# A change to a kernel

A Trainium2 kernel in Tile. Each change is traced through the code before it is run; then its result is given, and at the end why.

## The inputs

From the reference program:

~~~python
D_MODEL = 1024
BATCH = 1
SEQ = 1024
DEPTH = 1
HEAD_DIM = 64
N_Q_HEADS = 8
N_KV_HEADS = 2
Q_PER_KV = N_Q_HEADS // N_KV_HEADS
ATTN_WIDTH = N_Q_HEADS * HEAD_DIM
KV_WIDTH = N_KV_HEADS * HEAD_DIM
WINDOW = 128
BLOCK = 128
N_BUCKETS = 32
MAX_DISTANCE = 128
SSM_HEAD_DIM = 64
SSM_HEADS = 8
SSM_GROUPS = 2
HEADS_PER_GROUP = SSM_HEADS // SSM_GROUPS
SSM_WIDTH = SSM_HEADS * SSM_HEAD_DIM
D_STATE = 128
CONV_K = 4
CHUNK = 128
XBC_WIDTH = SSM_WIDTH + 2 * SSM_GROUPS * D_STATE
MIX_WIDTH = ATTN_WIDTH + SSM_WIDTH
IN_WIDTH = ATTN_WIDTH + 2 * KV_WIDTH + SSM_WIDTH + XBC_WIDTH + SSM_HEADS
D_FF = -(-8 * D_MODEL // (3 * 256)) * 256
EPS = 1e-6
kernel_name = "hymba_swa_sink_ssd_adaln_block"
_first_inputs = setup_inputs
_narrow_inputs = setup_inputs
~~~

The reference program's inputs, by name, type and shape:

~~~text
x: float32 [1, 1024, 1024]
c: float32 [1, 1024]
ada_w: float32 [1, 1024, 6144]
ada_b: float32 [1, 6144]
norm1: float32 [1, 1024]
w_in: float32 [1, 1024, 2312]
conv_w: float32 [1, 4, 1024]
conv_b: float32 [1, 1024]
dt_bias: float32 [1, 8]
A_log: float32 [1, 8]
D_skip: float32 [1, 8]
sinks: float32 [1, 8]
attn_out_norm: float32 [1, 512]
ssm_out_norm: float32 [1, 512]
w_o: float32 [1, 1024, 1024]
norm2: float32 [1, 1024]
w_gate_up: float32 [1, 1024, 5632]
w_down: float32 [1, 2816, 1024]
rel_bias: float32 [32, 8]
final_norm: float32 [1024]
~~~

## The kernel

This version passes the check below. Lines that stand in the diff are not repeated here, as marked.

~~~python
from contextlib import ExitStack
import concourse.bass as bass
import concourse.tile as tile
from concourse import mybir
from concourse._compat import with_exitstack
F32 = mybir.dt.float32
F32R = mybir.dt.float32r
AF = mybir.ActivationFunctionType
ALU = mybir.AluOpType
AX = mybir.AxisListType
PSUM = bass.MemoryType.PSUM
DRAM = bass.MemoryType.DRAM
P = 128
D = 1024
KT = 8
NF = 22
# ... lines 17 to 27 stand in the diff
    nc = tc.nc
    PS = ctx.enter_context(tc.tile_pool(name="ps", bufs=4, space=PSUM))
    DR = ctx.enter_context(tc.tile_pool(name="dr", bufs=1, space=DRAM))
    p_main = ctx.enter_context(tc.tile_pool(name="p_main", bufs=1))
    FR = p_main.tile([P, FR_N], F32R, name="FR")
    FP = p_main.tile([P, FP_N], F32, name="FP")
    def view(t, kb, shape):
        o, n = int(kb * 256), 1
        for d in shape:
            n *= d
        v = t[:, o:o + n]
        if len(shape) == 2:
            v = v.rearrange("p (a b) -> p a b", a=shape[0])
        elif len(shape) == 3:
            v = v.rearrange("p (a b c) -> p a b c", a=shape[0], b=shape[1])
        return v
    class Ring:
        def __init__(self, slots):
            self.slots, self.i = slots, 0
        def __call__(self, shape):
            t, kb = self.slots[self.i % len(self.slots)]
            self.i += 1
            return view(t, kb, shape)
    def ring_at(t, kb, size, n):
        return Ring([(t, kb + size * i) for i in range(n)])
    def dma(out, in_):
        tc.keep_in_program_order(nc.sync.dma_start(out, in_))
    def mm_bank(name):
        return PS.tile([P, 512], F32, tag="mm", bufs=4, name=name)
    def sm_bank(name):
        return PS.tile([P, 512], F32, tag="sm", bufs=4, name=name)
    def sub(out, a, b):
        nc.vector.tensor_tensor(out=out, in0=a, in1=b, op=ALU.subtract)
    def mul(out, a, b):
        nc.vector.tensor_tensor(out=out, in0=a, in1=b, op=ALU.mult)
    def add(out, a, b):
        nc.vector.tensor_tensor(out=out, in0=a, in1=b, op=ALU.add)
    def split(h, l, raw):
        nc.scalar.copy(h, raw)
        sub(l, raw, h.bitcast(F32))
    def mm3(ps, lh, ll, rh, rl, first, last):
        nc.tensor.matmul(ps, lhsT=lh, rhs=rh, start=first, stop=False)
        nc.tensor.matmul(ps, lhsT=lh, rhs=rl, start=False, stop=False)
        nc.tensor.matmul(ps, lhsT=ll, rhs=rh, start=False, stop=last)
    off = [0]
    def M(n):
        off[0] += n
        assert off[0] <= FP_MISC
        return FP[:, off[0] - n:off[0]]
    rings = {}
    def ring(shape, tag, bufs):
        n = 1
        for d in shape:
            n *= d
        if tag not in rings:
            rings[tag] = [[M(n) for _ in range(bufs)], 0]
        r = rings[tag]
        r[1] += 1
        ap = r[0][(r[1] - 1) % bufs]
        return ap if len(shape) == 1 else ap.rearrange("p (a b) -> p a b", a=shape[0])
    p_f1 = ExitStack()
    FA = p_f1.enter_context(tc.tile_pool(name="p_f1a", bufs=1)).tile([P, FA_N], F32, name="FA")
    p_w = tc.tile_pool(name="p_w", bufs=1)
    WV = p_w.__enter__().tile([P, 4 * 1296], F32R, name="WV")
    raw_ring = ring_at(FP, FP_MISC / 256, 4, 3)
    ws_ring = ring_at(FR, 80, 8, 3)
# ... lines 94 to 109 stand in the diff
    def rstd_of(ss, n, name, count):
        r = ring([count], f"rstd{count}", 4)
        nc.vector.tensor_scalar(out=r, in0=ss, scalar1=1.0 / n, scalar2=EPS, op0=ALU.mult, op1=ALU.add)
        nc.gpsimd.tensor_tensor(out=r, in0=r, in1=mhalf[:, 0:count], op=ALU.pow)
        return r
    def load_norm_x(t):
        xt = xa_t[t]
        dma(xt, x[t * P:(t + 1) * P, :])
        return xt
    def norm_rows(xt, name):
        ss = ring([1], "ss1", 4)
        nc.scalar.activation(sq_full, xt, AF.Square, accum_out=ss)
        r = rstd_of(ss, D, "r_" + name, 1)
        nc.vector.tensor_scalar(out=xt, in0=xt, scalar1=r, scalar2=None, op0=ALU.mult)
    xa = [load_norm_x(t) for t in range(4)]
    ps = sm_bank("ps_prm")
    nc.tensor.transpose(ps[:, 0:120], prm_r, ident[0:120, 0:120])
    pt = M(120)
    nc.vector.tensor_copy(pt, ps[:, 0:120])
    cond = M(8)
    th8 = M(8)
    nc.scalar.activation(th8, pt[:, C_C:C_C + 8], AF.Tanh, scale=0.5)
    nc.vector.scalar_tensor_tensor(out=cond, in0=th8, scalar=1.0, in1=pt[:, C_C:C_C + 8], op0=ALU.add, op1=ALU.mult)
    nc.vector.tensor_scalar(out=cond, in0=cond, scalar1=0.5, scalar2=None, op0=ALU.mult)
    nc.vector.tensor_scalar(out=bcb[:, 16:24], in0=bcb[:, 16:24], scalar1=0.5, scalar2=None, op0=ALU.mult)
# ... lines 135 to 143 stand in the diff
    g1 = M(8)
    def gemv_cols(accs, sh, g, kt, norm_col, sec, banks):
        ps = banks(f"ps_gv{sec}_{kt}")
        nc.tensor.matmul(ps[:, 0:1], lhsT=accs[0], rhs=ones[:, 0:1], start=True, stop=True)
        nc.tensor.matmul(ps[:, 1:2], lhsT=accs[1], rhs=ones[:, 0:1], start=True, stop=True)
        cb = C_ADAB + 8 * sec + kt
        add(sh[:, kt:kt + 1], ps[:, 0:1], pt[:, cb:cb + 1])
        nc.vector.scalar_tensor_tensor(out=g[:, kt:kt + 1], in0=ps[:, 1:2], scalar=1.0, in1=pt[:, cb + 8:cb + 9], op0=ALU.add, op1=ALU.add)
        mul(g[:, kt:kt + 1], g[:, kt:kt + 1], pt[:, norm_col + kt:norm_col + kt + 1])
    def h_tile(h, xts, kt, sh, g, name, banks):
        ps = banks("ps_" + name)
        for i in range(4):
# ... lines 156 to 162 stand in the diff
        n = 1
        for d in shape:
            n *= d
        raw = raw_ring(shape)
        hl = ws_ring([2, n])
        h, l = hl[:, 0], hl[:, 1]
        if len(shape) == 2:
            h, l = (v.rearrange("p (a b) -> p a b", a=shape[0]) for v in (h, l))
        return raw, h, l
    def load_w(src, shape):
        raw, h, l = wtiles(shape)
        dma(raw, src)
        split(h, l, raw)
        return h, l
    acc5 = [sm_bank(f"qk0_{f}") for f in range(4)] + [mm_bank("qk0_4")]
    hts = [[], []]
# ... lines 179 to 192 stand in the diff
        for f in range(5):
            mm3(acc5[f], wh[:, f * P:(f + 1) * P], wl[:, f * P:(f + 1) * P], h[:, 0], h[:, 1], kt == 0, kt == KT - 1)
    qk = [view(FA, 56.25, [5, 512]), view(FA, 0, [5, 512])]
    for f in range(5):
        nc.scalar.copy(qk[0][:, f], acc5[f])
    xb = [load_norm_x(t) for t in range(4, 8)]
    for t in range(4):
        norm_rows(xb[t], f"xb{t}")
    for kt in range(KT):
        hts[1].append(h_tile(view(FR, 32 + 4 * kt, [2, 512]), xb, kt, sh1, g1, f"h1_{kt}", mm_bank))
    wv = []
    for kt in range(KT):
        raw = raw_ring([648])
        dma(raw, w_vz[kt])
        w2 = view(WV, 1296 / 256 * (kt - 4), [2, 648]) if kt >= 4 else view(FR, 64 + 5.0625 * kt if kt < 3 else 104, [2, 648])
        h, l = w2[:, 0], w2[:, 1]
        split(h, l, raw)
        wv.append((h, l))
    v_sb = [view(FA, 10 + 0.5 * t, [P]) for t in range(8)]
    gz_ring = ring_at(FA, 32, 2, 2)
    gz_d = [DR.tile([P, 512], F32, tag=f"gzd{t}", name=f"gzd{t}") for t in range(8)]
    dtr = M(64).rearrange("p (a b) -> p a b", a=8)
    def vz_tile(t):
        hb, o = hts[t // 4], (t % 4) * P
        pa, pb = mm_bank(f"vza{t}"), mm_bank(f"vzb{t}")
        for half, ps in ((0, pa), (1, pb)):
            c = slice(324 * half, 324 * half + 324)
            for kt in range(KT):
                hh, hl = hb[kt][:, 0, o:o + P], hb[kt][:, 1, o:o + P]
                mm3(ps[:, 0:324], hh, hl, wv[kt][0][:, c], wv[kt][1][:, c], kt == 0, kt == KT - 1)
        nc.scalar.copy(v_sb[t], pa[:, 0:P])
        gz = gz_ring([512])
        for ps, a, b, o2 in ((pa, 128, 324, 0), (pb, 0, 316, 196)):
            n = b - a
            th = th_ring([512])
            nc.scalar.activation(th[:, 0:n], ps[:, a:b], AF.Tanh, scale=0.5)
# ... lines 229 to 239 stand in the diff
        split(h, l, raw)
        ps = mm_bank(f"psqk1_{f}")
        fm_tile(1, h, l, ps)
        nc.scalar.copy(qk[1][:, f], ps)
    oh = view(FA, 44, [384])[0:32]
    nc.scalar.dma_start(oh, cst[0:32, K_OH:K_OH + 384])
    mk = view(FA, 45.5, [384])[0:8]
    nc.scalar.dma_start(mk, cst[0:8, K_MASK:K_MASK + 384])
    relt = M(8)[0:32]
# ... lines 249 to 256 stand in the diff
    nc.scalar.dma_start(gr, bass.AP(gd.tensor, gd.offset, [[0, P], [1, 3072]]))
    tb = view(FA, 36, [8, 256])
    nc.scalar.dma_start(tb, bass.AP(gr.tensor, gr.offset + 127, [[3071, P], [384, 8], [1, 256]]))
    p_w.__exit__(None, None, None)
# ... lines 261 to 267 stand in the diff
        for k in range(4):
            nc.tensor.transpose(ps[:, k * P:(k + 1) * P], yn[:, k * P:(k + 1) * P], ident)
        pv = ps.rearrange("p (k t) -> p k t", k=4)
        nc.scalar.copy(m[:, 0, :, o:o + P], pv)
        sub(m[:, 1, :, o:o + P], pv, m[:, 0, :, o:o + P].bitcast(F32))
    def attn(t):
        q, o = qk[t // 4], (t % 4) * P
        nk = 1 if t == 0 else 2
# ... lines 276 to 281 stand in the diff
            rows = slice(64 * g, 64 * g + 64)
            ks = [(q, 512 // 4 * (t % 4 - nk + 1), W)] if t % 4 >= nk - 1 else [(qk[t // 4 - 1], 384, P), (q, 0, P)]
            for u in range(2):
                c = 256 * u
                for src, k0, n in ks:
# ... lines 287 to 300 stand in the diff
        add(ds, ds, es)
        nc.vector.reciprocal(out=ds, in_=ds)
        pT = view(FB, 8, [8, 2, P])
        per = 4 // nk
        for j in range(0, 8, per):
            ps = sm_bank(f"pst{t}_{j}")
            for a in range(per):
                for b in range(nk):
                    c = (a * nk + b) * P
                    nc.tensor.transpose(ps[:, c:c + P], sc[:, j + a, ko + b * P:ko + (b + 1) * P], ident)
            nc.scalar.copy(pT[:, j:j + per, 0:nk], ps.rearrange("p (a b q) -> p a b q", a=per, b=nk))
        py = sm_bank(f"psy{t}")
        for h in range(8):
            g = h // 4
            for b in range(nk):
                tk = t - nk + 1 + b
                nc.tensor.matmul(py[:, h * 64:(h + 1) * 64], lhsT=pT[:, h, b], rhs=v_sb[tk][:, 64 * g:64 * g + 64], start=(b == 0), stop=(b == nk - 1))
# ... lines 318 to 326 stand in the diff
    xraw_ring = ring_at(FA, 52, 2.125, 2)
    xbc_sb = [[view(FA, 16 + 2 * f, [512]) for f in range(8)],
              [view(FA, 56.25 + 2 * f if f < 5 else 26 + 2 * f, [512]) for f in range(8)]]
    def xbc_tile(half, f):
        h, l = load_w(w_xbc[f], [KT, P])
        ps = mm_bank(f"psx{half}_{f}")
        fm_tile(half, h, l, ps)
        rw = xraw_ring([515])
        nc.vector.tensor_copy(rw[:, 0:3], halo[:, f])
        nc.scalar.copy(rw[:, 3:515], ps)
        if half == 0:
            nc.vector.tensor_copy(halo[:, f], rw[:, 512:515])
        y = xbc_sb[half][f]
        cw = lambda k: pt[:, C_CW + 8 * k + f:C_CW + 8 * k + f + 1]
        nc.vector.tensor_scalar(out=y, in0=rw[:, 0:512], scalar1=cw(0), scalar2=pt[:, C_CB + f:C_CB + f + 1], op0=ALU.mult, op1=ALU.add)
        for k in range(1, 4):
            nc.vector.scalar_tensor_tensor(out=y, in0=rw[:, k:k + 512], scalar=cw(k), in1=y, op0=ALU.mult, op1=ALU.add)
        th = th_ring([512])
        nc.scalar.activation(th, y, AF.Tanh, scale=0.5)
        nc.vector.scalar_tensor_tensor(out=y, in0=th, scalar=1.0, in1=y, op0=ALU.add, op1=ALU.mult)
    state = view(FA, 50, [512])
    def ssd_prep(half):
        x_ = dtr[:, 4 * half:4 * half + 4].rearrange("p a b -> p (a b)")
        w = ring([6, 32], "spw", 1)
        e, u, d, iz, ln, dt = (w[:, i] for i in range(6))
        nc.vector.scalar_tensor_tensor(out=e, in0=x_, scalar=-1.0, in1=x_, op0=ALU.mult, op1=ALU.max)
        nc.scalar.activation(e, e, AF.Exp, scale=-1.0)
        nc.vector.tensor_scalar(out=u, in0=e, scalar1=1.0, scalar2=None, op0=ALU.add)
        nc.scalar.activation(ln, u, AF.Ln)
        nc.vector.tensor_scalar(out=d, in0=u, scalar1=-1.0, scalar2=None, op0=ALU.add)
        nc.vector.tensor_scalar(out=iz, in0=d, scalar1=0.0, scalar2=None, op0=ALU.is_equal)
        add(ln, ln, iz)
        add(d, d, iz)
        nc.vector.reciprocal(out=d, in_=d)
        mul(ln, ln, d)
        mul(ln, ln, e)
        nc.vector.scalar_tensor_tensor(out=dt, in0=x_, scalar=0.0, in1=ln, op0=ALU.max, op1=ALU.add)
        s = ring([3, 32], "ssd_s", 2)
        dta, dth, dtd = s[:, 0], s[:, 1], s[:, 2]
        mul(dta.rearrange("p (a b) -> p a b", b=8), dt.rearrange("p (a b) -> p a b", b=8), aneg.unsqueeze(1).to_broadcast([P, 4, 8]))
        nc.vector.tensor_scalar(out=dth, in0=dt, scalar1=0.5, scalar2=None, op0=ALU.mult)
        ps = sm_bank(f"psc{half}")
        for i, m in enumerate((tri, ones, strict)):
            nc.tensor.matmul(ps[:, 32 * i:32 * i + 32], lhsT=m, rhs=dta, start=True, stop=True)
        ex = ring([3, 32], "ssd_e", 2)
# ... lines 372 to 397 stand in the diff
            nc.tensor.matmul(ps[:, g * P:(g + 1) * P], lhsT=xb_[4 + g][:, o:o + P], rhs=xb_[6 + g][:, o:o + P], start=True, stop=True)
# ... lines 399 to 409 stand in the diff
        xs = view(FB, 6, [3, 512])
# ... lines 411 to 417 stand in the diff
            for g in range(2):
                nc.tensor.matmul(ps[:, 256 * g:256 * g + 256], lhsT=xb_[6 + g][:, o:o + P], rhs=state[:, 256 * g:256 * g + 256], start=True, stop=True)
            mul(hd(y), hd(ps), bch(ex[:, 0, hs]))
            add(y, y, xs[:, 0])
        ps = sm_bank(f"ydg{t}")
        for h in range(8):
            nc.tensor.matmul(ps[:, 64 * h:64 * h + 64], lhsT=E[:, h], rhs=xs[:, 1, 64 * h:64 * h + 64], start=True, stop=True)
        add(y, ps, y if t > 0 else xs[:, 0])
        gz = gz_ring([512])
        nc.scalar.dma_start(gz, gz_d[t])
        mul(y, y, gz)
        if t < 7:
            ps = sm_bank(f"st{t}")
            for g in range(2):
                nc.tensor.matmul(ps[:, 256 * g:256 * g + 256], lhsT=bt[:, g], rhs=xs[:, 2, 256 * g:256 * g + 256], start=True, stop=True)
# ... lines 433 to 465 stand in the diff
        xbc_tile(0, f)
    for t in range(4, 8):
        attn(t)
    prep = ssd_prep(0)
    for t in range(4):
# ... lines 471 to 487 stand in the diff
    hf_ring = ring_at(FA, 66.25, 2, 2)
    sq_full = view(FB, 12, [D])
    def out_proj(half):
        xr = []
        for t in range(4):
            r = view(FA, 16 + 4 * t, [D])
            dma(r, x[(4 * half + t) * P:(4 * half + t + 1) * P, :])
            xr.append(r)
        for e in range(2):
            banks = [mm_bank(f"wo{half}{e}{t}") for t in range(4)]
            for u in range(4):
                raw, h, l = wtiles([2, 512])
                dma(raw, w_o[e, u])
                for j in range(2):
                    nw = pt[:, C_AON + 2 * u + j:C_AON + 2 * u + j + 1]
                    nc.scalar.activation(h[:, j], raw[:, j], AF.Copy, scale=nw)
                    nc.vector.scalar_tensor_tensor(out=l[:, j], in0=raw[:, j], scalar=nw, in1=h[:, j].bitcast(F32), op0=ALU.mult, op1=ALU.subtract)
                for t in range(4):
                    m = mix[half][u // 2]
                    for j in range(2):
                        k = (2 * u + j) % 4
                        mm3(banks[t], m[:, 0, k, t * P:(t + 1) * P], m[:, 1, k, t * P:(t + 1) * P], h[:, j], l[:, j], u == 0 and j == 0, u == 3 and j == 1)
# ... lines 510 to 516 stand in the diff
        xn = []
        for t in range(4):
            ss = ring([1], "ss1", 4)
            nc.scalar.activation(sq_full, xr[t], AF.Square, accum_out=ss)
            r = rstd_of(ss, D, f"r2_{half}{t}", 1)
            n = xr[t]
            nc.vector.tensor_scalar(out=n, in0=xr[t], scalar1=r, scalar2=None, op0=ALU.mult)
            xn.append(n)
        for kt in range(KT):
            h_tile(h2[half][kt], xn, kt, sh2, g2, f"h2{half}_{kt}", sm_bank)
    act = {}
    def gate_up(f, half):
        pss = []
        for s in range(2):
            if half == 0 or f not in resident:
                h, l = load_w(w_gu[f + NF * s], [KT, P])
                resident[(f, s)] = (h, l)
            h, l = resident[(f, s)]
            ps = mm_bank(f"psgu{f}{s}{half}")
            for kt in range(KT):
                t = h2[half][kt]
                mm3(ps, h[:, kt], l[:, kt], t[:, 0], t[:, 1], kt == 0, kt == KT - 1)
            pss.append(ps)
        ah = act_slot(f, half)
        act[f, half] = ah
        sg = rb["sg"]([512])
        nc.scalar.activation(sg, pss[0], AF.Silu)
        mul(sg, sg, pss[1])
        nc.scalar.copy(ah[:, 0], sg)
        sub(ah[:, 1], sg, ah[:, 0].bitcast(F32))
    resident = {}
    wdn = {}
    rb = {"sg": ring_at(FB, 16, 2, 2)}
# ... lines 550 to 560 stand in the diff
        ps = mm_bank(name)
        for i, f in enumerate(fs):
            w = wdn[f, e]
            a, o = act[f, t // 4], (t % 4) * P
            mm3(ps, a[:, 0, o:o + P], a[:, 1, o:o + P], w[:, 0], w[:, 1], i == 0, i == len(fs) - 1)
        return ps
    out_proj(0)
# ... lines 568 to 581 stand in the diff
        gate_up(f, 1)
    gate2 = None
    for b, fs in enumerate(FBLOCKS):
        if b > 0:
            for f in fs:
                resident[f] = True
                gate_up(f, 0)
# ... lines 589 to 595 stand in the diff
            for e in range(2):
                load_dn(fs, e)
                for t in range(8):
                    ps = down_tile(fs, t, e, f"dn{b}{e}{t}")
                    es = slice(512 * e, 512 * e + 512)
                    if b == 0:
                        nc.scalar.copy(yacc[t][:, es], ps)
# ... lines 603 to 621 stand in the diff
                r = rstd_of(s1, D, f"rf{t}", 1)
                nc.vector.scalar_tensor_tensor(out=yacc[t], in0=yacc[t], scalar=r, in1=fnb, op0=ALU.mult, op1=ALU.mult)
                dma(out[t * P:(t + 1) * P, :], yacc[t])
def _constants():
    import numpy as np
    k = np.zeros((P, K_N), np.float32)
# ... lines 628 to 636 stand in the diff
    bucket = np.where(n < 16, n, np.minimum(large, 31)).astype(np.int32)
    ok = (dist >= 0) & (dist < 128)
    k[0:32, K_OH:K_OH + 384] = (np.arange(32)[:, None] == bucket[None, :]) & ok[None, :]
    k[0:8, K_MASK:K_MASK + 384] = np.where(ok, 0.0, NEG)[None, :]
    return k
def _layout(inputs):
    import numpy as np
    a = {k: np.asarray(v) for k, v in inputs.items()}
    o = {}
    o["x"] = a["x"].reshape(1024, D)
    ada = a["ada_w"][0].reshape(8, P, 6, 8, P)
    o["ada01"] = ada[:, :, 0:2].transpose(3, 1, 2, 0, 4)
    o["ada_rest"] = a["ada_w"][0].reshape(8, P, 6, D)[:, :, 2:].transpose(2, 0, 1, 3)
    w = a["w_in"][0]
    q = w[:, 0:512].reshape(D, 2, 4, 64).transpose(0, 2, 1, 3).reshape(D, 512)
    o["w_qk"] = np.concatenate([q, w[:, 512:640]], 1).reshape(8, P, 640)
    o["w_vz"] = np.concatenate([w[:, 640:1280], w[:, 2304:2312]], 1).reshape(8, P, 648)
    o["w_xbc"] = w[:, 1280:2304].reshape(8, P, 8, P).transpose(2, 1, 0, 3)
    o["w_o"] = a["w_o"][0].reshape(4, 2, P, 2, 512).transpose(3, 0, 2, 1, 4)
    o["w_gu"] = a["w_gate_up"][0].reshape(8, P, 44, P).transpose(2, 1, 0, 3)
    o["w_dn"] = a["w_down"][0]
    o["prm"] = np.concatenate([a[k].reshape(-1, P) for k in
                               ("c", "ada_b", "norm1", "norm2", "attn_out_norm", "ssm_out_norm", "conv_w", "conv_b")], 0)
    o["bc"] = np.concatenate([a[k].reshape(-1) for k in ("dt_bias", "A_log", "D_skip", "sinks")])
    o["rel"] = a["rel_bias"]
    o["adab_g"] = a["ada_b"].reshape(6, D)[[2, 5]]
    o["fnorm"] = a["final_norm"]
    o["cst"] = _constants()
    return {k: np.ascontiguousarray(v) for k, v in o.items()}
def kernel(**inputs):
    import concourse.bacc as bacc
    from concourse.bass_utils import run_bass_kernel_spmd
    arrays = _layout(inputs)
    nc = bacc.Bacc("TRN2", target_bir_lowering=False, num_devices=1, dynamic_dma_scratch_size=1024)
    args = [nc.dram_tensor(f"in_{k}", v.shape, mybir.dt.from_np(v.dtype), kind="ExternalInput").ap() for k, v in arrays.items()]
    args.append(nc.dram_tensor("out", (1024, D), F32, kind="ExternalOutput").ap())
    with tile.TileContext(nc) as tc:
        hymba_layer(tc, *args)
    r = run_bass_kernel_spmd(nc, [{f"in_{k}": v for k, v in arrays.items()}], core_ids=[0])
    return r.results[0]["out"].reshape(1, 1024, D)
~~~

## The check

Each version is built for the chip and then run in the instruction-level simulator with its race detector on. The run must end, and the outputs must be finite and agree with the reference within bounds. A version can fail by a data race, a semaphore race, a deadlock, NaN or inf, wrong values, a read of memory that it has not written, or a refusal by the build. The simulator fills memory that was never written with NaN and refuses most reads of bytes that still belong to an earlier tile. Tile gives a tile its slot at its first write; tiles of one tag take their slots in the order in which the code first writes them, while other ready work may be reordered; a deadlock over slots is found when the kernel is built.

## Change 1, to the kernel above

~~~diff
--- before.py
+++ after.py
@@ -17,11 +17,11 @@
 EPS = 1e-6
 NEG = -1e30
 C_C, C_ADAB, C_N1, C_N2, C_AON, C_SON, C_CW, C_CB = 0, 8, 56, 64, 72, 76, 80, 112
-K_ID, K_TRI, K_TRIQ, K_STR, K_ONE, K_OH, K_MASK = 0, 128, 256, 384, 512, 640, 1024
-K_N = 1408
-FP_MISC = 1792
-FR_N, FP_N, FA_N, FB_N, GR_N, GF_N = 113 * 256, FP_MISC + 3072, 70 * 256 + 64, 5184, 8192, 58 * 256
-FBLOCKS = [list(range(a, b)) for a, b in ((0, 4), (4, 8), (8, 12), (12, 16), (16, 20), (20, 22))]
+K_ID, K_TRI, K_STR, K_ONE, K_SEL, K_OH, K_MASK = 0, 128, 256, 384, 512, 524, 908
+K_N = 1292
+FP_MISC = 1728
+FR_N, FP_N, FA_N, FB_N, GR_N, GF_N = 113 * 256 + 128, FP_MISC + 3072, 70 * 256 + 64, 5184, 10240, 50 * 256
+FBLOCKS = [list(range(a, b)) for a, b in ((0, 4), (4, 6), (6, 10), (10, 14), (14, 18), (18, 22))]
 @with_exitstack
 def hymba_layer(ctx: ExitStack, tc: tile.TileContext, x, ada01, ada_rest, w_qk, w_vz, w_xbc,
                 w_o, w_gu, w_dn, prm, bc, rel, adab_g, fnorm, cst, out):
@@ -94,16 +94,16 @@
     xa_t = [view(FA, 4 * t, [D]) for t in range(8)]
     ada_ring = ring_at(FA, 32, 8, 2)
     hf_ring = ring_at(FA, 48, 2, 2)
-    gacc_ring = ring_at(FA, 52, 0.5, 4)
+    gacc_ring = ring_at(FA, 52, 1, 2)
     th_ring = ring_at(FA, 66.25, 2, 2)
     sq_full = view(FA, 66.25, [D])
     kc = M(K_OH)
-    prm_r = M(P)[0:120]
+    prm_r = view(FA, 52, [P])[0:120]
     nc.scalar.dma_start(prm_r, prm)
     nc.scalar.dma_start(kc, cst[:, 0:K_OH])
     bcb = M(32)
     nc.scalar.dma_start(bcb, bc.partition_broadcast(P))
-    ident, tri, triq = kc[:, K_ID:K_ID + P], kc[:, K_TRI:K_TRI + P], kc[:, K_TRIQ:K_TRIQ + P]
+    ident, tri = kc[:, K_ID:K_ID + P], kc[:, K_TRI:K_TRI + P]
     strict, ones = kc[:, K_STR:K_STR + P], kc[:, K_ONE:K_ONE + P]
     mhalf = M(8)
     nc.vector.memset(mhalf, -0.5)
@@ -135,9 +135,12 @@
     aneg = M(8)
     nc.scalar.activation(aneg, bcb[:, 8:16], AF.Exp)
     nc.vector.tensor_scalar(out=aneg, in0=aneg, scalar1=-1.0, scalar2=None, op0=ALU.mult)
+    aneg4 = M(32).rearrange("p (r h) -> p r h", r=4)
+    for r in range(4):
+        nc.vector.tensor_scalar(out=aneg4[:, r], in0=aneg, scalar1=1.0 if r < 2 else -1.0, scalar2=None, op0=ALU.mult)
+    sel = [kc[:, K_SEL + j:K_SEL + j + 1] for j in range(4)]
+    delta = kc[:, K_SEL + 4:K_SEL + 12]
     dtb, dskip, sinkb = bcb[:, 0:8], bcb[:, 16:24], bcb[:, 24:32]
-    strr = view(FR, 112, [P])
-    nc.vector.tensor_copy(strr, strict)
     for t in range(4):
         norm_rows(xa[t], f"xa{t}")
     sh1 = M(8)
@@ -156,7 +159,7 @@
             nc.tensor.transpose(ps[:, i * P:(i + 1) * P], xts[i][:, kt * P:(kt + 1) * P], ident)
         hf = hf_ring([512])
         nc.scalar.activation(hf, ps, AF.Identity, scale=g[:, kt:kt + 1], bias=sh[:, kt:kt + 1])
-        nc.vector.tensor_copy(h[:, 0], hf)
+        nc.scalar.copy(h[:, 0], hf)
         sub(h[:, 1], hf, h[:, 0].bitcast(F32))
         return h
     def wtiles(shape):
@@ -179,14 +182,11 @@
     for kt in range(KT):
         blk = ada_ring([2, 8, P])
         dma(blk, ada01[kt])
-        accs = []
-        for s in range(2):
-            a = gacc_ring([P])
-            nc.vector.tensor_scalar(out=a, in0=blk[:, s, 0], scalar1=cond[:, 0:1], scalar2=None, op0=ALU.mult)
-            for kk in range(1, 8):
-                nc.vector.scalar_tensor_tensor(out=a, in0=blk[:, s, kk], scalar=cond[:, kk:kk + 1], in1=a, op0=ALU.mult, op1=ALU.add)
-            accs.append(a)
-        gemv_cols(accs, sh1, g1, kt, C_N1, 0, mm_bank)
+        a = gacc_ring([2, P])
+        nc.vector.tensor_scalar(out=a, in0=blk[:, :, 0], scalar1=cond[:, 0:1], scalar2=None, op0=ALU.mult)
+        for kk in range(1, 8):
+            nc.vector.scalar_tensor_tensor(out=a, in0=blk[:, :, kk], scalar=cond[:, kk:kk + 1], in1=a, op0=ALU.mult, op1=ALU.add)
+        gemv_cols((a[:, 0], a[:, 1]), sh1, g1, kt, C_N1, 0, mm_bank)
         wh, wl = load_w(w_qk[kt], [640])
         h = h_tile(view(FR, 4 * kt, [2, 512]), xa, kt, sh1, g1, f"h0_{kt}", mm_bank)
         hts[0].append(h)
@@ -229,11 +229,38 @@
             nc.vector.scalar_tensor_tensor(out=gz[:, o2:o2 + n], in0=th[:, 0:n], scalar=1.0, in1=ps[:, a:b], op0=ALU.add, op1=ALU.mult)
         add(dtr[:, t], pb[:, 316:324], dtb)
         nc.scalar.dma_start(gz_d[t], gz)
-    for t in range(8):
-        vz_tile(t)
     def fm_tile(half, h, l, bank, kts=range(KT)):
         for kt in kts:
             mm3(bank, h[:, kt], l[:, kt], hts[half][kt][:, 0], hts[half][kt][:, 1], kt == 0, kt == KT - 1)
+    for t in range(4):
+        vz_tile(t)
+    def ada_row(sec, a):
+        for kk in range(8):
+            raw = raw_ring([D])
+            dma(raw, ada_rest[sec - 2, kk])
+            if kk == 0:
+                nc.vector.tensor_scalar(out=a, in0=raw, scalar1=cond[:, 0:1], scalar2=None, op0=ALU.mult)
+            else:
+                nc.vector.scalar_tensor_tensor(out=a, in0=raw, scalar=cond[:, kk:kk + 1], in1=a, op0=ALU.mult, op1=ALU.add)
+        return a
+    def gate(sec, g, a):
+        ada_row(sec, a)
+        row = raw_ring([D])[0:1]
+        dma(row, adab_g[(sec - 2) // 3:(sec - 2) // 3 + 1])
+        add(a[0:1], a[0:1], row)
+        for e in range(2):
+            ps = sm_bank(f"psg{sec}_{e}")
+            nc.tensor.matmul(ps, lhsT=ones, rhs=a[:, 512 * e:512 * e + 512], start=True, stop=True)
+            nc.scalar.copy(g[e], ps)
+    arow = [view(FA, 0, [D]), view(FA, 4, [D])]
+    gate1 = [view(FA, 14, [512]), view(FA, 48, [512])]
+    gate(2, gate1, arow[0])
+    sh2, g2 = M(8), M(8)
+    a3, a4 = ada_row(3, arow[1]), ada_row(4, arow[0])
+    for kt in range(KT):
+        gemv_cols((a3[:, kt * P:(kt + 1) * P], a4[:, kt * P:(kt + 1) * P]), sh2, g2, kt, C_N2, 3, sm_bank)
+    for t in range(4, 8):
+        vz_tile(t)
     for f in range(5):
         raw, h, l = wtiles([KT, P])
         dma(raw, w_qk.rearrange("k p f -> p k f")[:, :, f * P:(f + 1) * P])
@@ -249,8 +276,8 @@
     nc.scalar.dma_start(relt, rel)
     ps = sm_bank("ps_rel")
     nc.tensor.matmul(ps[0:8, 0:384], lhsT=relt, rhs=oh, start=True, stop=True)
-    grow = view(FA, 14, [384])[0:8]
-    add(grow, ps[0:8, 0:384], mk)
+    grow = view(FA, 52, [384])[0:8]
+    nc.vector.scalar_tensor_tensor(out=grow, in0=ps[0:8, 0:384], scalar=8.0, in1=mk, op0=ALU.mult, op1=ALU.add)
     gd = DR.tile([8, 384], F32, tag="gd", name="gd")
     nc.scalar.dma_start(gd, grow)
     gr = DR.tile([P, 3072], F32, tag="gr", name="gr")
@@ -261,7 +288,6 @@
     FB = p_f1.enter_context(tc.tile_pool(name="p_f1b", bufs=1)).tile([P, FB_N], F32, name="FB")
     mix = [[view(FR, 64, [2, 4, 512]), view(FR, 0, [2, 4, 512])], [view(FR, 16, [2, 4, 512]), view(FR, 32, [2, 4, 512])]]
     y_ring = ring_at(FA, 44, 2, 2)
-    sq_half = view(FA, 48, [512])
     def mix_out(yn, t, part, name):
         m, o = mix[t // 4][part], (t % 4) * P
         ps = sm_bank("psm_" + name)
@@ -276,6 +302,8 @@
         ko = P if t == 0 else 0
         W = nk * P
         sc = view(FB, 0, [8, 256])
+        st = ring([4, 8], "ast", 2)
+        negm, ds, es, mx = (st[:, j] for j in range(4))
         for j in range(4):
             ps = sm_bank(f"pss{t}_{j}")
             g = j % 2
@@ -287,14 +315,11 @@
                     nc.tensor.matmul(ps[:, c:c + n], lhsT=q[rows, 2 * (j // 2) + u, o:o + P], rhs=src[rows, 4, k0:k0 + n], start=True, stop=True)
                     c += n
             h0 = 4 * g + 2 * (j // 2)
-            pv = ps.rearrange("p (g k) -> p g k", g=2)[:, :, 0:W]
-            nc.vector.scalar_tensor_tensor(out=sc[:, h0:h0 + 2, ko:256], in0=pv, scalar=0.125, in1=tb[:, h0:h0 + 2, ko:256], op0=ALU.mult, op1=ALU.add)
-        st = ring([3, 8], "ast", 2)
-        negm, ds, es = st[:, 0], st[:, 1], st[:, 2]
-        nc.vector.tensor_reduce(out=negm, in_=sc[:, :, ko:256], axis=AX.X, op=ALU.max)
-        nc.vector.tensor_tensor(out=negm, in0=negm, in1=sinkb, op=ALU.max)
-        sub(es, sinkb, negm)
-        nc.vector.tensor_scalar(out=negm, in0=negm, scalar1=-1.0, scalar2=None, op0=ALU.mult)
+            for h in (h0, h0 + 1):
+                nc.vector.tensor_tensor_reduce(out=sc[:, h, ko:256], in0=ps[:, 256 * (h - h0):256 * (h - h0) + W], in1=tb[:, h, ko:256], scale=0.125,
+                                               scalar=sinkb[:, h:h + 1], op0=ALU.add, op1=ALU.max, accum_out=mx[:, h:h + 1])
+        sub(es, sinkb, mx)
+        nc.vector.tensor_scalar(out=negm, in0=mx, scalar1=-1.0, scalar2=None, op0=ALU.mult)
         nc.scalar.activation(es, es, AF.Exp)
         for h in range(8):
             nc.scalar.activation(sc[:, h, ko:256], sc[:, h, ko:256], AF.Exp, bias=negm[:, h:h + 1], accum_out=ds[:, h:h + 1])
@@ -318,9 +343,9 @@
         y = y_ring([512])
         mul(y.rearrange("p (h d) -> p h d", h=8), py.rearrange("p (h d) -> p h d", h=8), ds.unsqueeze(2).to_broadcast([P, 8, 64]))
         ss = ring([1], "ss1", 4)
-        nc.scalar.activation(sq_half, y, AF.Square, accum_out=ss)
+        nc.scalar.activation(view(FB, 14, [512]), y, AF.Square, accum_out=ss)
         r = rstd_of(ss, 512, f"ra{t}", 1)
-        nc.vector.tensor_scalar(out=y, in0=y, scalar1=r, scalar2=None, op0=ALU.mult)
+        nc.scalar.activation(y, y, AF.Copy, scale=r)
         mix_out(y, t, 0, f"a{t}")
     halo = M(24).rearrange("p (a b) -> p a b", a=8)
     nc.vector.memset(halo, 0.0)
@@ -372,26 +397,35 @@
         nc.scalar.activation(ex.rearrange("p a b -> p (a b)"), ps[:, 0:96], AF.Exp)
         nc.vector.tensor_scalar(out=ex[:, 0], in0=ex[:, 0], scalar1=0.5, scalar2=None, op0=ALU.mult)
         mul(dtd, dth, ex[:, 2])
-        hl = view(FR, 112.5 + 0.25 * half, [2, 32])
-        nc.vector.tensor_copy(hl[:, 0], dta)
-        sub(hl[:, 1], dta, hl[:, 0].bitcast(F32))
-        return s, ex, hl
+        dta4 = view(FB, 16, [4, 32])
+        mul(dta4.rearrange("p c (r h) -> p c r h", r=4), dt.rearrange("p (c h) -> p c h", h=8).unsqueeze(2).to_broadcast([P, 4, 4, 8]),
+            aneg4.unsqueeze(1).to_broadcast([P, 4, 4, 8]))
+        ps = sm_bank(f"pacs{half}")
+        nc.tensor.matmul(ps[:, 0:P], lhsT=dta4.rearrange("p c q -> p (c q)"), rhs=tri, start=True, stop=True)
+        zh = view(FR, 112, [P])
+        nc.scalar.copy(zh, ps[:, 0:P])
+        z = view(FB, 16.5, [P])
+        nc.vector.tensor_scalar(out=z, in0=ps[:, 0:P], scalar1=sel[1], scalar2=None, op0=ALU.mult)
+        nc.vector.scalar_tensor_tensor(out=z, in0=zh.bitcast(F32), scalar=sel[0], in1=z, op0=ALU.mult, op1=ALU.add)
+        vt = view(FR, 112.5 + 0.5 * half, [P])
+        nc.vector.tensor_scalar(out=vt, in0=z, scalar1=sel[3], scalar2=sel[2], op0=ALU.mult, op1=ALU.add)
+        nc.vector.tensor_scalar(out=z, in0=z, scalar1=sel[2], scalar2=sel[3], op0=ALU.mult, op1=ALU.add)
+        w2 = view(FR, 104 + 4 * half, [8, P])
+        mul(w2, z.unsqueeze(1).to_broadcast([P, 8, P]), delta.unsqueeze(2).to_broadcast([P, 8, P]))
+        return s, ex, vt, w2
     def hd(ap):
         return ap.rearrange("p (h d) -> p h d", h=8)
     def bch(ap):
         return ap.unsqueeze(2).to_broadcast([P, 8, 64])
     def ssd_chunk(t, prep):
-        s, ex, hl = prep
+        s, ex, vt, w2 = prep
         half, o = t // 4, (t % 4) * P
         xb_, hs = xbc_sb[half], slice(8 * (t % 4), 8 * (t % 4) + 8)
-        R = view(FR, 104, [2, 8, P])
-        for i in range(2):
-            mul(R[:, i], tri.unsqueeze(1).to_broadcast([P, 8, P]), hl[:, i, hs].bitcast(F32).unsqueeze(2).to_broadcast([P, 8, P]))
+        rows = slice(32 * (t % 4), 32 * (t % 4) + 32)
         E = view(FB, 0, [8, P])
         for j in range(2):
             ps = sm_bank(f"seg{t}_{j}")
-            for i in range(2):
-                nc.tensor.matmul(ps, lhsT=strr, rhs=R[:, i, 4 * j:4 * j + 4].rearrange("p h l -> p (h l)"), start=(i == 0), stop=(i == 1))
+            nc.tensor.matmul(ps, lhsT=vt[rows], rhs=w2[rows, 4 * j:4 * j + 4].rearrange("p h l -> p (h l)"), start=True, stop=True)
             nc.scalar.activation(E[:, 4 * j:4 * j + 4].rearrange("p h l -> p (h l)"), ps, AF.Exp)
         ps = sm_bank(f"cb{t}")
         for g in range(2):
@@ -399,11 +433,12 @@
         for g in range(2):
             nc.tensor.transpose(ps[:, 256 + g * P:256 + (g + 1) * P], xb_[4 + g][:, o:o + P], ident)
         cb = view(FB, 4, [2, P])
-        mul(cb, ps[:, 0:256].rearrange("p (g l) -> p g l", g=2), triq.unsqueeze(1).to_broadcast([P, 2, P]))
+        nc.vector.scalar_tensor_tensor(out=cb, in0=ps[:, 0:256].rearrange("p (g l) -> p g l", g=2), scalar=0.25, in1=tri.unsqueeze(1).to_broadcast([P, 2, P]), op0=ALU.mult, op1=ALU.mult)
         bt = view(FB, 5, [2, P])
         nc.scalar.activation(bt.rearrange("p g n -> p (g n)"), ps[:, 256:512], AF.Copy, scale=0.5)
-        e4 = E.rearrange("p (g h) l -> p g h l", g=2)
-        mul(e4, e4, cb.unsqueeze(2).to_broadcast([P, 2, 4, P]))
+        for g in range(2):
+            e = E[:, 4 * g:4 * g + 4]
+            nc.vector.scalar_tensor_tensor(out=e, in0=e, scalar=1.0, in1=cb[:, g].unsqueeze(1).to_broadcast([P, 4, P]), op0=ALU.min, op1=ALU.mult)
         ps = sm_bank(f"xst{t}")
         for f in range(4):
             nc.tensor.transpose(ps[:, f * P:(f + 1) * P], xb_[f][:, o:o + P], ident)
@@ -411,7 +446,7 @@
         nc.scalar.copy(xs[:, 0], ps)
         mul(hd(xs[:, 1]), hd(xs[:, 0]), bch(s[:, 1, hs]))
         mul(hd(xs[:, 2]), hd(xs[:, 0]), bch(s[:, 2, hs]))
-        mul(hd(xs[:, 0]), hd(xs[:, 0]), bch(dskip))
+        nc.gpsimd.tensor_tensor(out=hd(xs[:, 0]), in0=hd(xs[:, 0]), in1=bch(dskip), op=ALU.mult)
         y = y_ring([512])
         if t > 0:
             ps = sm_bank(f"yoff{t}")
@@ -433,33 +468,15 @@
             if t == 0:
                 nc.scalar.copy(state, ps)
             else:
-                mul(hd(state), hd(state), bch(ex[:, 1, hs]))
+                nc.gpsimd.tensor_tensor(out=hd(state), in0=hd(state), in1=bch(ex[:, 1, hs]), op=ALU.mult)
                 add(state, state, ps)
         ss = ring([2], "ss2", 4)
         for g in range(2):
-            nc.scalar.activation(sq_half[:, 0:256], y[:, 256 * g:256 * g + 256], AF.Square, accum_out=ss[:, g:g + 1])
+            nc.scalar.activation(view(FB, 12, [256]), y[:, 256 * g:256 * g + 256], AF.Square, accum_out=ss[:, g:g + 1])
         r = rstd_of(ss, 4 * 256, f"rs{t}", 2)
         for g in range(2):
             nc.vector.tensor_scalar(out=y[:, 256 * g:256 * g + 256], in0=y[:, 256 * g:256 * g + 256], scalar1=r[:, g:g + 1], scalar2=0.5, op0=ALU.mult, op1=ALU.mult)
         mix_out(y, t, 1, f"s{t}")
-    def ada_row(sec, a):
-        for kk in range(8):
-            raw = raw_ring([D])
-            dma(raw, ada_rest[sec - 2, kk])
-            if kk == 0:
-                nc.vector.tensor_scalar(out=a, in0=raw, scalar1=cond[:, 0:1], scalar2=None, op0=ALU.mult)
-            else:
-                nc.vector.scalar_tensor_tensor(out=a, in0=raw, scalar=cond[:, kk:kk + 1], in1=a, op0=ALU.mult, op1=ALU.add)
-        return a
-    def gate(sec, g, a):
-        ada_row(sec, a)
-        row = raw_ring([D])[0:1]
-        dma(row, adab_g[(sec - 2) // 3:(sec - 2) // 3 + 1])
-        add(a[0:1], a[0:1], row)
-        for e in range(2):
-            ps = sm_bank(f"psg{sec}_{e}")
-            nc.tensor.matmul(ps, lhsT=ones, rhs=a[:, 512 * e:512 * e + 512], start=True, stop=True)
-            nc.scalar.copy(g[:, 512 * e:512 * e + 512], ps)
     for t in range(4):
         attn(t)
     for f in range(8):
@@ -471,17 +488,9 @@
         ssd_chunk(t, prep)
     for f in range(8):
         xbc_tile(1, f)
-    arow = [view(FA, 0, [D]), view(FA, 4, [D])]
-    gate1 = view(FA, 10, [D])
-    gate(2, gate1, arow[0])
     prep = ssd_prep(1)
     for t in range(4, 8):
         ssd_chunk(t, prep)
-    sh2 = M(8)
-    g2 = M(8)
-    a3, a4 = ada_row(3, arow[1]), ada_row(4, arow[0])
-    for kt in range(KT):
-        gemv_cols((a3[:, kt * P:(kt + 1) * P], a4[:, kt * P:(kt + 1) * P]), sh2, g2, kt, C_N2, 3, sm_bank)
     x1_d = [DR.tile([P, D], F32, tag=f"x1d{t}", name=f"x1d{t}") for t in range(8)]
     h2 = [[view(FR, 64 + 4 * k if k < 4 else 4 * k - 16, [2, 512]) for k in range(8)], [view(FR, 16 + 4 * k, [2, 512]) for k in range(8)]]
     wot_ring = ring_at(FA, 52, 2.125, 2)
@@ -510,7 +519,7 @@
             for t in range(4):
                 es = slice(512 * e, 512 * e + 512)
                 tmp = wot_ring([512])
-                mul(tmp, banks[t], gate1[:, es])
+                mul(tmp, banks[t], gate1[e])
                 add(xr[t][:, es], xr[t][:, es], tmp)
         for t in range(4):
             dma(x1_d[4 * half + t], xr[t])
@@ -550,11 +559,13 @@
     def act_slot(f, half):
         i = f % 4
         return view(FR, 48 + 4 * i, [2, 512]) if half == 0 else view(GR, 4 * i, [2, 512])
-    def load_dn(fs, e):
+    def load_dn(fs, e, scaled=False):
         for f in fs:
             raw = rb["rawd"]([512])
             dma(raw, w_dn[f * P:(f + 1) * P, 512 * e:512 * e + 512])
             w = rb["wd"]([2, 512])
+            if scaled:
+                mul(raw, raw, gate2[:, 512 * e:512 * e + 512])
             split(w[:, 0], w[:, 1], raw)
             wdn[f, e] = w
     def down_tile(fs, t, e, name):
@@ -568,14 +579,15 @@
     for f in FBLOCKS[0]:
         gate_up(f, 0)
     out_proj(1)
+    print("misc used", off[0])
     p_f1.close()
     p_g = ctx.enter_context(tc.tile_pool(name="p_g", bufs=1))
     GR = p_g.tile([P, GR_N], F32R, name="GR")
     GF = p_g.tile([P, GF_N], F32, name="GF")
     rb["sg"] = ring_at(GF, 38, 2, 2)
     rb["rawd"] = ring_at(GF, 32, 2, 3)
-    rb["wd"] = Ring([(FR, 104), (FR, 108)] + [(GR, 16 + 4 * i) for i in range(4)])
-    x1_ring = ring_at(GF, 50, 4, 2)
+    rb["wd"] = Ring([(FR, 104), (FR, 108)] + [(GR, 16 + 4 * i) for i in range(6)])
+    x1_ring = raw_ring
     yacc = [view(GF, 4 * t, [D]) for t in range(8)]
     resident = {}
     for f in FBLOCKS[0]:
@@ -589,7 +601,7 @@
                 gate_up(f, 1)
         if b == len(FBLOCKS) - 2:
             gate2 = view(GF, 42, [D])
-            gate(5, gate2, view(GF, 50, [D]))
+            gate(5, [gate2[:, 0:512], gate2[:, 512:1024]], view(GF, 46, [D]))
             fnb = view(GF, 46, [D])
             dma(fnb, fnorm.partition_broadcast(P))
         if b < len(FBLOCKS) - 1:
@@ -603,19 +615,20 @@
                     else:
                         add(yacc[t][:, es], yacc[t][:, es], ps)
         else:
-            load_dn(fs, 0)
-            load_dn(fs, 1)
+            for t in range(8):
+                x1 = x1_ring([D])
+                dma(x1, x1_d[t])
+                mul(yacc[t], yacc[t], gate2)
+                add(yacc[t], yacc[t], x1)
+            load_dn(fs, 0, True)
+            load_dn(fs, 1, True)
             for t in range(8):
                 ss = ring([2], "ss2", 4)
-                x1 = x1_ring([D])
-                dma(x1, x1_d[t])
                 for e in range(2):
                     ps = down_tile(fs, t, e, f"dn{b}{e}{t}")
                     es = slice(512 * e, 512 * e + 512)
                     ya = yacc[t][:, es]
                     add(ya, ya, ps)
-                    mul(ya, ya, gate2[:, es])
-                    add(ya, ya, x1[:, es])
                     nc.scalar.activation(rb["sg"]([512]), ya, AF.Square, accum_out=ss[:, e:e + 1])
                 s1 = ring([1], "ss1", 4)
                 add(s1, ss[:, 0:1], ss[:, 1:2])
@@ -628,9 +641,14 @@
     i = np.arange(P)
     k[:, K_ID:K_ID + P] = np.eye(P)
     k[:, K_TRI:K_TRI + P] = i[:, None] <= i[None, :]
-    k[:, K_TRIQ:K_TRIQ + P] = 0.25 * (i[:, None] <= i[None, :])
     k[:, K_STR:K_STR + P] = i[:, None] > i[None, :]
     k[:, K_ONE:K_ONE + P] = 1.0
+    r = (i // 8) % 4
+    k[:, K_SEL] = np.where(r % 2 == 0, 1.0, -1.0)
+    k[:, K_SEL + 1] = r % 2
+    k[:, K_SEL + 2] = r < 2
+    k[:, K_SEL + 3] = r >= 2
+    k[:, K_SEL + 4:K_SEL + 12] = (i % 8)[:, None] == np.arange(8)[None, :]
     dist = 255 - np.arange(384)
     n = np.maximum(dist, 0)
     large = 16 + (np.log(np.maximum(n, 1) / 16) / np.log(128 / 16) * 16).astype(np.int32)
~~~

### Trace

1. The diff, in order.
- Constants: `K_SEL` replaces `K_TRIQ`; `FP_MISC` 1792 to 1728, `FR_N` +128, `GR_N` 10240, `GF_N` 50*256, new `FBLOCKS`.
- `gacc_ring`, `prm_r` on FA 52; `aneg4`, `sel`, `delta` added; `strr` dropped.
- `h_tile`: the split copy moves to ScalarE.
- Both adaLN sections accumulate in one `[2, P]` operand.
- `ada_row`, `gate(2)` and the `sh2`, `g2` columns move between `vz_tile(3)` and `vz_tile(4)`; `gate1` is at FA 14 and 48.
- `grow` to FA 52, mask table scaled by 8.
- `attn`: `tensor_tensor_reduce`; the squares go to FB 14.
- SSD: `dta4`, `zh`, `z`, `vt`, `w2`, K=32 matmuls, `ALU.min`, two GpSimd multiplies.
- Tail: scaled `load_dn`, `x1_ring = raw_ring`, eight `wd` slots, a print.

2. Space in bytes per partition. FR 29056*4 = 116224; FP 4800*4 = 19200; FA 17984*4 = 71936; the larger third part, WV or FB, is 5184*4 = 20736. The sum is 228096. The SBUF page gives 224 KiB = 229376; less `dynamic_dma_scratch_size=1024` leaves 228352 if that size is per partition. It fits by at most 256. Phase two: 116224 + 19200 + 40960 + 51200 = 227584, smaller.

3. The `M` budget. `kc` loses 116 columns, `prm_r` 128; `aneg4` adds 32 and `ring([4, 8], "ast", 2)` adds 16. Net is -196 while `FP_MISC` falls 64, so whatever fitted 1792 fits 1728. The raw ring starts at 1728/256 = 6.75 and ends at 4800 = `FP_N`.

4. Constant table. `K_SEL` 512 holds four selectors plus `delta` at 516..524; `K_OH` 524..908; `K_MASK` 908..1292 = `K_N`. `kc` loads `cst[:, 0:524]`, so `sel` and `delta` are written before use.

5. FA overlaps early. `prm_r` takes 52..52.5, `gacc_ring` 52..54. The transpose reads `prm_r` earlier in the code than the first `gacc_ring` write, and both are regions of one tile, so Tile orders them. `blk[:, :, kk]` is `[P,2,P]`, as is `a`.

6. The moved adaLN. `arow` is FA 0..8, over `xa` whose last reader is `h0_7`. `gate1[0]` is 14..16, above `v_sb` (10..14); `gate1[1]` is 48..50, over the finished `hf_ring` and below `state` at 50. `qk[1]` (0..10) is written after the `gemv_cols` reads. Does anything overwrite `gate1` before `out_proj(1)`? `oh` is 44..45.5, `mk` 45.5..47, `y_ring` 44..48, `grow` 52..53.5, `xraw_ring` 52..56.25, `xbc_sb` 16..32, 36..42 and 56.25..66.25, `xr` 16..32. None touches 14..16 or 48..50. `wv` sits in WV, FR 64..79.2 and 104..109.1; `ada_row` uses only FP, so the later `vz_tile(4..7)` still finds its weights.

7. Does the added work jam the slots? `gate` takes one `sm` bank per half and copies it out; the `acc5` sm banks were drained by `nc.scalar.copy(qk[0][:, f], acc5[f])`. The sync queue's raw loads follow their consumers in code order, and no consumer needs a later load.

8. Attention. The old score was ps*0.125 + rel + mask. The table is now 8*rel + mask, so (ps + tb)*0.125 = ps*0.125 + rel + mask/8, and -1.25e29 still exponentiates to 0. The `scale` has to apply to the op0 result; the numbers chosen fit that. For t=0, W=128 and `tb[:, h, 128:256]`; for t=5, W=256, `in0` is `ps[:, 0:256]` or `256:512`. One operand is PSUM, one SBUF, which the PSUM page permits. `mx` need not be the exact maximum, since `negm` and `es` both use it. Whether the builder accepts a pointer as `scalar` is not shown.

9. FB 14..16 is the tail of `pT` (8..16). The Square reads `y`, made from `py`, which read `pT`, so the overwrite comes after. In SSD, FB 12..13 lies past `xs` (6..12).

10. The SSD factors. `dta4` column q = 32c + 8r + h carries +dt*a for r<2, -dt*a for r>=2; with `tri`, `ps[q, l]` is the signed cumulative sum. For even r, z = zh; for odd r, z = ps - zh. Then `vt` is 1 for r<2 and the signed part for r>=2; the second z is the reverse. `delta` keeps h = q%8. The sum over 32 rows is acs[l] - acs[s], as wanted, with both high and low parts kept. `z` is read for `vt` before being rewritten in place.

11. Row ranges. t=0 uses 0..32, t=2 64..96, t=3 96..128. K=32 starts at 0/32/64/96 are legal by the Trainium skill's TensorE page. Do different row tiles share a PSUM bank at once? Each `seg` bank gets one matmul, and the slot is reused only after ScalarE's Exp has read it. `w2` is FR 104..112, `zh` 112..112.5, `vt` 112.5..113.5 = `FR_N`. Half 1 does not overwrite half 0's `vt` or `w2`; `dta4` and `z` in FB 16..17 are ordered through the one FB tile.

12. For s > l the difference is positive, so Exp can grow, possibly to inf if the decay over 128 tokens exceeds 88. The old masked sum avoided this. Then `op0=ALU.min` with 1.0 gives 1, times `cb`, which is 0 there by `tri`; no inf*0 occurs. For s <= l the value is at most 1 up to rounding. Results stay finite; an intermediate inf depends on A_log and dt, whose draw is left out. This remains an open risk.

13. GpSimd multiplies: `xs`, `dskip`, `state` and `ex` are all SBUF. `add(state, state, ps)` stays on VectorE. The cores work on their own partitions. Tile supplies the waits.

14. Tail. Last block is 18..21: `load_dn` for e=0 and 1 makes 8 weights; `wd` has 2 + 6 = 8 slots, GR 16..40 = 10240 columns. Block 4,5 uses act slots 0,1; block 6..9 uses 2,3,0,1, all distinct. (acc)*gate2 + x1 + a@(w*gate2) equals the old formula. Is `gate2` ready? It is set at b = 4, before b = 5. `a` and `fnb` share GF 46..50 with the DMA after the matmul reads; `x1` in FP ring slots follows `x1_d` writes from `out_proj`. The `print` is host-side.

15. Weighing. No certain fault stands. The riskiest new access is the K=32 product with its unmasked Exp, closed by `op0=ALU.min` and the zeros of `cb`; what remains open is an intermediate inf, the build's view of `tensor_tensor_reduce`, and at most 256 bytes of space. The forecast is a pass.

Verdict before the run: it passes the check (chance of passing: 70 in 100).

### Result

The version produced NaN or inf.

~~~text
NonfiniteError: dt.float32@seg0_0_2288_set:[[512, 128], [1, 512]]_acted has 27117 nonfinite elements, 41.37725830078125%
~~~

## Trying a fix

Step 12 found it. `seg0_0` is the bank that the Exp reads for chunk 0, heads 0 to 3: 128 by 512, 65536 elements. The 27117 nonfinite ones (41.377%) fit within the 32512 with s > l. `ALU.min` comes after Exp; the clamp must precede it.

~~~diff
--- before.py
+++ after.py
@@ -427,5 +427,7 @@
             ps = sm_bank(f"seg{t}_{j}")
             nc.tensor.matmul(ps, lhsT=vt[rows], rhs=w2[rows, 4 * j:4 * j + 4].rearrange("p h l -> p (h l)"), start=True, stop=True)
-            nc.scalar.activation(E[:, 4 * j:4 * j + 4].rearrange("p h l -> p (h l)"), ps, AF.Exp)
+            ev = E[:, 4 * j:4 * j + 4].rearrange("p h l -> p (h l)")
+            nc.vector.tensor_scalar(out=ev, in0=ps, scalar1=0.0, scalar2=None, op0=ALU.min)
+            nc.scalar.activation(ev, ev, AF.Exp)
         ps = sm_bank(f"cb{t}")
         for g in range(2):
~~~

Every Exp input is now at most 0, so `E` stays finite, and `tri` still zeroes s > l through `cb`. The entries with s <= l change only where rounding made them positive. The patch adds no tile or bytes; Tile orders the in-place Exp after the clamp. Left open are cancellation in large cumulative sums, the unproved `tensor_tensor_reduce` values and the rewritten tail, none of which this result has settled. A pass is likely. Chance of passing: 80 in 100.

The patched version passed the check.

The pass confirms that bounding the argument before `Exp` removes the infinities, at t=0 and in the later chunks. The outputs of the whole changed kernel, with `tensor_tensor_reduce` and the rewritten tail, also agreed with the reference within the check's bounds. The patched version was not run on a chip. It removes the infinity that the check rejects, giving up the Exp straight from PSUM for one more VectorE pass per bank. The later `ALU.min` is now redundant. "Every Exp input is now at most 0" is true of the `seg` Exp that the patch edits, not of every Exp in the kernel: `nc.scalar.activation(aneg, bcb[:, 8:16], AF.Exp)` has no such bound.

## Why change 1 failed

The deciding rule is the check's own: a version fails by NaN or inf, and the run shows it applied to an intermediate result. Before the change, the `strr` and `R` product summed only s < k <= l, so the entries with s > l reached `Exp` as 0. The change gives `Exp` acs[l] - acs[s] there, which is positive and has no upper bound in the code.

On a chip the code's `min` would give 1 and `cb`'s zero would remove it, so only the checker objects; how VectorE's `min` treats infinity is not run.

The trace in hindsight. Step 12 went wrong in its weighing, not in its reading. It had the positive entries, the threshold and the masked sum that the change dropped, then wrote "Results stay finite; an intermediate inf depends on A_log and dt". It treated the later `op0=ALU.min` with 1.0 as a near-guard.

A cap applied to `E` is itself a sign that values above 1 are expected there. Over up to 127 tokens, a mean decay of about 0.7 per token is enough for 88. The exact inputs are not printed, so the size was uncertain but the missing bound was not. The patched version supplies that bound with `scalar1=0.0` and `op0=ALU.min` on the argument.

Step 15 named this as the riskiest access, yet called it "closed by `op0=ALU.min`", which does not hold under this check; it also listed the intermediate inf as open and still forecast a pass. The other two open points, the build's view of `tensor_tensor_reduce` and the small margin of space, did not fail the patched version.

Two smaller slips did not decide the result. Step 1 says the mask table is scaled by 8, but `scalar=8.0` scales the relative bias in `ps` and `mk` is added unscaled, as step 8 has it. Step 6 says `ada_row` uses only FP, but its accumulator `arow` is in FA, which still leaves the `wv` weights untouched.

To carry over. When a change replaces a masked exponent by an unmasked difference, bound the argument on the masked side before `Exp`, unless it is known to stay below about 88, where fp32 overflows; a `min` or zero mask after it does not satisfy a check that rejects infinities in intermediates.
